# A change to a kernel

A Trainium2 kernel in raw Bass. Each change is traced through the code before it is run; then its result is given, and at the end why.

## The inputs

From the reference program:

~~~python
D_MODEL = 1024
BATCH = 1
SEQ = 512
DEPTH = 2
GRID_W = 64
CTX_LEN = 256
N_MIXERS = 2
RET_HEADS = 4
RET_QK_DIM = D_MODEL // RET_HEADS
RET_V_DIM = 2 * D_MODEL // RET_HEADS
RET_CHUNK = 128
ROPE_BASE = 10000.0
NA_HEADS = 16
NA_HEAD_DIM = D_MODEL // NA_HEADS
NA_MAX_KH = 8
NA_KW = 16
FFN_DIM = 2816
CONV_W = 3
NORM_EPS = 1e-6
kernel_name = "hybrid_retention_natten_convffn_dit"
_drawn_inputs = setup_inputs
def setup_inputs(seed: int = 0) -> dict:
    key = jax.random.key(seed)
    ks = jax.random.split(key, 24)
    f32 = jnp.float32
    n_ret = (DEPTH + 1) // 2
    n_na = DEPTH // 2
    kh = min(NA_MAX_KH, SEQ // GRID_W)
    nrm = lambda k, shape, fan_in: jax.random.normal(k, shape, f32) * fan_in ** -0.5
    hk = RET_HEADS * RET_QK_DIM
    hv = RET_HEADS * RET_V_DIM
    dlog0 = jnp.asarray(np.log(-np.log(1.0 - 2.0 ** (-5.0 - np.arange(RET_HEADS)))).astype(np.float32))
    return {
        "x": jax.random.normal(ks[0], (BATCH, SEQ, D_MODEL), f32),
        "c": jax.random.normal(ks[1], (BATCH, D_MODEL), f32),
        "ctx": jax.random.normal(ks[2], (BATCH, CTX_LEN, D_MODEL), f32),
        "c_ctx": jax.random.normal(ks[3], (D_MODEL,), f32),
        "ada_w": nrm(ks[4], (DEPTH, D_MODEL, 6 * D_MODEL), D_MODEL),
        "ada_b": 0.02 * jax.random.normal(ks[5], (DEPTH, 6 * D_MODEL), f32),
        "norm1_w": 1.0 + 0.02 * jax.random.normal(ks[6], (DEPTH, D_MODEL), f32),
        "norm2_w": 1.0 + 0.02 * jax.random.normal(ks[7], (DEPTH, D_MODEL), f32),
        "ret_w_in": nrm(ks[8], (n_ret, D_MODEL, 2 * hk + 2 * hv), D_MODEL),
        "ret_decay_fwd": dlog0[None] + 0.01 * jax.random.normal(ks[9], (n_ret, RET_HEADS), f32),
        "ret_decay_bwd": dlog0[None] + 0.01 * jax.random.normal(ks[10], (n_ret, RET_HEADS), f32),
        "ret_w_out": nrm(ks[11], (n_ret, hv, D_MODEL), hv),
        "na_w_qkv": nrm(ks[12], (n_na, D_MODEL, 3 * D_MODEL), D_MODEL),
        "na_rpb": 0.02 * jax.random.normal(ks[13], (n_na, NA_HEADS, 2 * kh - 1, 2 * NA_KW - 1), f32),
        "na_w_out": nrm(ks[14], (n_na, D_MODEL, D_MODEL), D_MODEL),
        "ffn_w_up": nrm(ks[15], (DEPTH, D_MODEL, 2 * FFN_DIM), D_MODEL),
        "ffn_conv_w": nrm(ks[16], (DEPTH, CONV_W, 2 * FFN_DIM), CONV_W),
        "ffn_conv_b": 0.02 * jax.random.normal(ks[17], (DEPTH, 2 * FFN_DIM), f32),
        "ffn_w_down": nrm(ks[18], (DEPTH, FFN_DIM, D_MODEL), FFN_DIM),
        "final_norm_w": 1.0 + 0.02 * jax.random.normal(ks[19], (D_MODEL,), f32),
    }
def setup_inputs(seed=0):
    import zlib
    import numpy as np
    out = dict(_drawn_inputs(seed))
    spreads = {}
    factors = {'norm1_w': 2.852,
     'norm2_w': 3.109,
     'na_rpb': 49.229,
     'ffn_conv_b': 3.662,
     'final_norm_w': 7.915}
    for name, (base, spread) in spreads.items():
        noise = np.random.default_rng([zlib.crc32(name.encode()), seed]).standard_normal(out[name].shape)
        drawn = base * np.exp(spread * noise) if base else spread * noise
        out[name] = __import__('jax').numpy.asarray(drawn.astype(out[name].dtype))
    for name, factor in factors.items():
        out[name] = (out[name] * factor).astype(out[name].dtype)
    return out
~~~

## The kernel

This version passes the check below. Parts that the changes do not touch are left out, as marked.

~~~python
from contextlib import ExitStack, contextmanager
import numpy as np
import concourse.bass as bass
from concourse import mybir
F32 = mybir.dt.float32
F32R = mybir.dt.float32r
ALU = mybir.AluOpType
ACT = mybir.ActivationFunctionType
P = 128
D = 1024
KC = D // P
LAT, CTX = 512, 256
TOK = LAT + CTX
ROWS, COLS = LAT // 64, 64
EPS = 1e-6
RH, RQK, RV = 4, 256, 512
VC = RV // P
TT = TOK // P
NH, ND, NKW = 16, 64, 16
# ... lines 20 to 22 left out
FC = F // P
GROUPS = (8, 8, 6)
UP_ADA, FIRST_ADA, DOWN_ADA = (1, 1, 1), (3, 3, 2), (2, 2, 2)
# ... lines 26 to 31 stand in the diff
SMALL = (("cond", 16), ("norm_w", 40), ("ada_b", 96), ("dlog", 8), ("cos_r", 8), ("sin_r", 8),
         ("cos_c", 64), ("sin_c", 64), ("conv", 2 * FC * 8), ("ident", P))
NSMALL = sum(n for _, n in SMALL)
class Tally:
    def __init__(self):
        self.base, self.n = 0, 0
    def now(self):
        return self.base + self.n if self.n else self.base
    def up(self, k=1):
        self.n += k
        return self.now()
# ... lines 43 to 53 left out
    for (t, base, n), (_, k) in zip(was, steps):
# ... lines 55 to 58 left out
    def next(self, counted=True):
# ... lines 60 to 63 left out
        before = self.taken[i].now()
        return i, full, (before if began else None), self.taken[i].up()
    def next_at(self, i, counted=True):
        turn, self.turn = self.turn, i
        got = self.next(counted)
        self.turn = turn
        return got
# ... lines 71 to 75 left out
def backbone(nc, x_in, weights, ada_first, ada, cond_rows, small_in, bias_in, masks_in, park, out):
    ctx = ExitStack()
    with ctx:
        def sem(name):
            return ctx.enter_context(nc.semaphore(name))
        def sb(name, shape, dt=F32, stack=ctx):
            return stack.enter_context(nc.sbuf_tensor(name, shape, dt))
# ... lines 83 to 86 left out
        h_hi = sb("h_hi", [P, KC, TOK], F32R)
        h_lo = sb("h_lo", [P, KC, TOK], F32R)
        raw = [sb(f"raw{i}", [P, D]) for i in range(2)]
# ... lines 90 to 92 left out
        mod = sb("mod", [P, 2, 48, 2])
        norm_a = sb("norm_a", [P, KC, 2])
        silu_c = sb("silu_c", [P, KC, 2])
        nothing = sb("nothing", [P, 1])
        ones = sb("ones", [P, P])
# ... lines 98 to 103 stand in the diff
            cols[name] = small[:, at:at + n]
            at += n
        cond = cols["cond"].rearrange("p (k c) -> p k c", c=2)
        norm_w = cols["norm_w"].rearrange("p (n k) -> p n k", k=KC)
        ada_b = cols["ada_b"].rearrange("p (l j) -> p l j", l=2)
        conv = cols["conv"].rearrange("p (l f c) -> p l f c", l=2, c=8)
        ident = cols["ident"]
        with ExitStack() as stage:
# ... lines 112 to 118 stand in the diff
                vg_hi = sb("vg_hi", [P, VC * TOK], F32R, part)
                vg_lo = sb("vg_lo", [P, VC * TOK], F32R, part)
                vo = sb("vo", [P, VC, TOK], stack=part)
                p_hi = [sb(f"p_hi{i}", [P, LAT], F32R, part) for i in range(2)]
# ... lines 123 to 126 left out
                logs = sb("logs", [P, RH, 8], stack=part)
# ... lines 128 to 134 left out
        with ExitStack() as stage:
# ... lines 136 to 143 left out
            bias = [sb(f"bias{i}", [P, 3, LAT], stack=stage) for i in range(2)]
            no_hi = sb("no_hi", [P, NP, LAT], F32R, stage)
            no_lo = sb("no_lo", [P, NP, LAT], F32R, stage)
            top = sb("top", [P, 2, 8], stack=stage)
        acc = [ctx.enter_context(nc.psum_tensor(f"acc{i}", [P, 2 * LAT], F32)) for i in range(2)]
# ... lines 149 to 161 stand in the diff
        sq_done, sq_added = sem("sq_done"), sem("sq_added")
        sums_done, root_done, diag_done, spread_done = sem("sums_done"), sem("root_done"), sem("diag_done"), sem("spread_done")
        norm_t, h_hi_done, h_lo_done = sem("norm_t"), sem("h_hi_done"), sem("h_lo_done")
        dist_ready, decay_exp = sem("dist_ready"), sem("decay_exp")
        v_used, v_full, v_hi_done, v_lo_done = sem("v_used"), sem("v_full"), sem("v_hi_done"), sem("v_lo_done")
        rope_done, qk_hi_done, qk_lo_done = sem("rope_done"), sem("qk_hi_done"), sem("qk_lo_done")
        p_hi_done, p_lo_done, pv_done, o_taken = sem("p_hi_done"), sem("p_lo_done"), sem("pv_done"), sem("o_taken")
        gate_mul, gate_hi, gate_lo = sem("gate_mul"), sem("gate_hi"), sem("gate_lo")
        conv_done, silu_done, act_mul = sem("conv_done"), sem("silu_done"), sem("act_mul")
        act_hi_done, act_lo_done = sem("act_hi_done"), sem("act_lo_done")
        rel_in, bias_done, parked = sem("rel_in"), sem("bias_done"), sem("parked")
        x_back = [sem("x_back0"), sem("x_back1")]
        n_hi_done = sem("n_hi_done")
# ... lines 175 to 188 left out
        def score_place(i, c0, n):
            at = (i % 2) * LAT + c0
            return acc[1][:, at:at + n]
        block = ctx.enter_context(nc.Block())
# ... lines 193 to 207 stand in the diff
                    sp.dma_start(raw[slot][:, :], weights[bass.ds(i * 2 + slot, 1), :, :].rearrange("a p n -> p (a n)"))\
                      .then_inc(raw_in[slot], 16)
            for k in range(KC):
                sp.wait_ge(x_ready, k + 1)
                sp.dma_start(out[:, k, :], x[:, k, 0:LAT]).then_inc(x_out, 16)
# ... lines 213 to 222 stand in the diff
            pool.wait_ge(norm_t, 2 * KC + 1)
            pool.dma_start(masks[:, :, :], masks_in).then_inc(masks_loaded, 16)
            zeros = [nv_hi[:, :, :, :].bitcast(F32), nv_lo[:, :, :, :].bitcast(F32)] + [prob[a][:, :] for a in range(QB)]
            zeros += [bias[i][:, :, :] for i in range(2)]
            for z in zeros:
                nc.gpsimd.memset(z, 0.0).then_inc(set_up, 1)
            pool.wait_ge(norm_t, 3 * KC)
# ... lines 230 to 259 left out
        def _(pe):
# ... lines 261 to 280 left out
            def product(tile, w, blocks, hi, lo, parts, ready=None):
                last = len(blocks) - 1
                for n, b in enumerate(blocks):
                    if ready is not None:
                        ready(n)
                    for m, (wt, mv) in enumerate(((w[0], hi), (w[0], lo), (w[1], hi))):
                        for c0, cn, _ in parts:
                            mm = nc.tensor.matmul(tile[:, c0:c0 + cn], wt[:, b * P:(b + 1) * P], mv[:, n, c0:c0 + cn],
                                                  start=(n == 0 and m == 0), stop=(n == last and m == 2))
                mm.then_inc(acc_full, 1)
# ... lines 291 to 311 stand in the diff
                    mm = nc.tensor.matmul(sums[:, 2 * t:2 * t + 2], ss[:, t * P:(t + 1) * P], ones[:, 0:2], start=True, stop=True)
                mm.then_inc(sums_done, 1)
            def spread_roots(parts):
                pe.wait_ge(diag_done, diags.up())
                for c0, cn, _ in parts:
                    mm = nc.tensor.matmul(spread[:, c0:c0 + cn], ones[:, :], ss[:, c0:c0 + cn], start=True, stop=True)
                mm.then_inc(spread_done, 1)
# ... lines 319 to 344 left out
            def token_values(first, ready):
# ... lines 346 to 349 left out
                for s in range(4):
                    wh, wl = next_chunk()
                    for d in range(2):
# ... lines 353 to 355 left out
                        for group, full in zip(groups, (acc_full, acc_full, v_full)):
                            for t, tile in group:
                                for m, (hs, ws) in enumerate(((h_hi, wh), (h_lo, wh), (h_hi, wl))):
                                    mm = nc.tensor.matmul(tile, hs[:, k, t * P:(t + 1) * P], ws[:, d * RV:(d + 1) * RV],
# ... lines 360 to 367 stand in the diff
                    pe.wait_ge(acc_taken[1], before)
                    pe.wait_ge(qk_lo_done, qk_split.up(4))
                elif i > 1:
                    pe.wait_ge(acc_taken[1], before - 1)
                for k0, q0, qn, c0, _, _, _ in BLOCKS[i]:
                    tile = score_place(i, c0, qn)
                    for d in range(2):
                        for m, (kt, q_left) in enumerate(((qk_hi, qk_hi), (qk_hi, qk_lo), (qk_lo, qk_hi))):
                            mm = nc.tensor.matmul(tile, kt[:, d, k0:k0 + P], q_left[:, 2 + d, q0:q0 + qn],
                                                  start=(d == 0 and m == 0), stop=(d == 1 and m == 2))
                mm.then_inc(acc_full, 1)
# ... lines 379 to 411 left out
            def out_projection(final=False):
                if not final:
                    pe.wait_ge(gate_lo, gates_split.up(VC))
                hi = vg_hi[:, :].rearrange("p (k t) -> p k t", k=VC)
                lo = vg_lo[:, :].rearrange("p (k t) -> p k t", k=VC)
                if final:
                    w = next_chunk()
                    tiles = []
                    for n0, n1 in ((0, VC - 1), (VC - 1, VC)):
                        pe.wait_ge(gate_lo, gates_split.up(n1 - n0))
                        for m in range(2):
                            if n0 == 0:
                                tiles.append(open_acc())
                            for n in range(n0, n1):
                                for p, (wt, mv) in enumerate(((w[0], hi), (w[0], lo), (w[1], hi))):
                                    for c0, cn, _ in PARTS:
                                        mm = nc.tensor.matmul(tiles[m][:, c0:c0 + cn], wt[:, (m * VC + n) * P:(m * VC + n + 1) * P],
                                                              mv[:, n, c0:c0 + cn], start=(n == 0 and p == 0),
                                                              stop=(n == VC - 1 and p == 2))
                            if n1 == VC:
                                mm.then_inc(acc_full, 1)
                for _ in range(1 if final else 0, OUT_SLOTS):
                    w = next_chunk()
                    for m in range(2):
                        product(open_acc(), w, range(m * VC, (m + 1) * VC), hi, lo, PARTS)
# ... lines 437 to 537 left out
            def pair(following):
# ... lines 539 to 583 left out
                    turn_pair_values()
                else:
# ... lines 586 to 593 stand in the diff
            with turns(pe, RH - 1, A.steps_at(*HEAD_A) + steps):
                head_front(False)
                head_attention(False)
            out_projection(True)
# ... lines 598 to 604 left out
            pe.wait_ge(set_up, 10)
# ... lines 606 to 622 left out
        def _(act):
# ... lines 624 to 626 left out
            squares_added, normed, dists, ropes, p_split, value_steps, o_left = (Tally() for _ in range(7))
            gated_chunks, gates_split, convs, products, decays = Tally(), Tally(), Tally(), Tally(), Tally()
            v_chunks, v_ends = Tally(), Tally()
            def split():
                i = slot[0]
                slot[0] = 1 - i
                act.wait_ge(raw_in[i], raws[i].up(16))
                nc.scalar.activation(w_hi[i][:, :], raw[i][:, :], ACT.Copy).then_inc(hi_split, 1)
            def wait_full():
                i, full, _, after = A.next()
                act.wait_ge(acc_full, full)
                return i, acc[i]
            def wait_after():
# ... lines 640 to 647 stand in the diff
                squares_added.up(n)
            def root(n, width):
                nc.scalar.activation(nothing[:, :], ones[:, 0:1], ACT.Sqrt)
                act.wait_ge(sums_done, roots.up())
                t = width // P
                nc.scalar.activation(rms[:, 0:t], sums[:, 0:2 * t].rearrange("p (t c) -> p t c", c=2)[:, :, 0],
                                     ACT.Sqrt, bias=EPS, scale=1.0 / n).then_inc(root_done, 1)
            def x_final():
                act.wait_ge(acc_taken[0], A.taken[0].now())
                act.wait_ge(acc_taken[1], A.taken[1].now())
            def final_square(i, after, m0, j, width):
                act.wait_ge(acc_taken[i], after)
                act.wait_ge(sq_added, squares_added.up() - 2)
# ... lines 661 to 673 stand in the diff
                                                   bias=mod[:, layer, shift + k, c:c + 1])
                    ins.then_inc(h_hi_done, 1)
            def key_hi(j):
                i, tile = wait_full()
                nc.scalar.activation(qk_hi[:, j, LAT:TOK], tile[:, LAT:TOK], ACT.Copy).then_inc(qk_hi_done, 1)
                split()
                act.wait_ge(rope_done, ropes.up())
                nc.scalar.activation(qk_hi[:, j, 0:LAT], S[2][:, 0:LAT], ACT.Copy).then_inc(qk_hi_done, 1)
# ... lines 682 to 685 left out
            def value_split():
                act.wait_ge(v_used, v_chunks.up())
                split()
            def take_values(first):
                for group, n in zip(value_groups(first), (0, 1, None)):
                    if group and n is not None:
                        wait_at(n)
                    elif group:
                        act.wait_ge(v_full, v_ends.up())
                    for t, tile in group:
# ... lines 696 to 707 stand in the diff
                nc.scalar.activation(far[:, :], dist[:, 0:640], ACT.Exp, scale=head_logs[:, 0:1], bias=head_logs[:, 2:3])\
                  .then_inc(decay_exp, 1)
                act.wait_ge(decay_exp, decays.up())
# ... lines 711 to 724 stand in the diff
            def head_attention(first):
                v0 = value_steps.now()
                def decayed(i):
                    _, _, _, after = A.next_at(1)
                    act.wait_ge(acc_taken[1], after)
                    nc.scalar.activation(p_hi[i % 2][:, :], S[i % 2][:, 0:LAT], ACT.Copy).then_inc(p_hi_done, 1)
                if first:
                    gate(0, *wait_at(0))
                decayed(0)
                decayed(1)
                if not first:
                    split()
# ... lines 737 to 741 left out
                nc.scalar.activation(vo[:, :, 0:LAT], o_ps[:, :, :], ACT.Copy).then_inc(o_taken, 1)
                i, tile = wait_at(0)
                nc.scalar.activation(vo[:, :, LAT:TOK], tile.rearrange("p (v t) -> p v t", t=CTX), ACT.Copy)\
                  .then_inc(acc_taken[0], 1)
# ... lines 746 to 761 left out
            def ffn(layer, parts, ends):
                width = parts[-1][0] + parts[-1][1]
                for n, size in enumerate(GROUPS):
# ... lines 765 to 788 left out
                    with turns(act, pairs, A.steps(2) + [(raws[0], 16), (raws[1], 16), (squares_added, 2 * last)]) as i:
                        for m in range(2):
                            t, after = wait_after()
                            split()
                            if last:
                                final_square(t, after, 2 * i + 2, m, width)
                    if pairs == 2:
                        for m in range(2):
                            t, after = wait_after()
# ... lines 798 to 815 stand in the diff
            steps += [(value_steps, 6), (o_left, 1), (gated_chunks, 4), (gates_split, 4), (v_chunks, 3), (v_ends, 1)]
            with turns(act, RH - 1, A.steps_at(*HEAD_A) + [(roots, 1)] + steps):
# ... lines 818 to 852 left out
            def take_values():
                _, tile = wait_at(1)
                nc.scalar.activation(S[2][:, 0:TOK], tile[:, 0:TOK], ACT.Copy).then_inc(acc_taken[1], 1)
                split()
# ... lines 857 to 925 left out
        def _(dve):
# ... lines 927 to 932 left out
            def step(ins):
                ins.then_inc(vec_step, 1)
                dve.wait_ge(vec_step, own_steps.up())
            def split():
                i = slot[0]
                slot[0] = 1 - i
                dve.wait_ge(hi_split, hi_splits.up())
                nc.vector.tensor_tensor(w_lo[i][:, :], raw[i][:, :], w_hi[i][:, :].bitcast(F32), ALU.subtract)\
                  .then_inc(lo_split, 1)
            def wait_full():
                i, full, _, after = A.next()
                dve.wait_ge(acc_full, full)
                return i, acc[i]
# ... lines 946 to 948 left out
            def add_squares(n, width):
                for k in range(n):
                    dve.wait_ge(sq_done, squares_made.up())
                    if k == 0:
                        ins = nc.vector.tensor_copy(ss[:, 0:width], S[0][:, 0:width])
                    else:
                        dve.wait_ge(sq_added, squares_made.now() - 1)
                        ins = nc.vector.tensor_tensor(ss[:, 0:width], ss[:, 0:width], S[k % 2][:, 0:width], ALU.add)
                    ins.then_inc(sq_added, 1)
            def add_square(j, width):
                dve.wait_ge(sq_done, squares_made.up())
                dve.wait_ge(sq_added, squares_made.now() - 1)
                nc.vector.tensor_tensor(ss[:, 0:width], ss[:, 0:width], S[j][:, 0:width], ALU.add).then_inc(sq_added, 1)
            def one_over(width):
                t = width // P
                dve.wait_ge(root_done, roots.up())
                step(nc.vector.reciprocal(rms[:, 0:t], rms[:, 0:t]))
                nc.vector.tensor_tensor(ss[:, 0:width].rearrange("p (t q) -> p t q", q=P),
                                        ident.rearrange("p (t q) -> p t q", t=1).to_broadcast([P, t, P]),
                                        rms[:, 0:t].rearrange("p (t q) -> p t q", q=1).to_broadcast([P, t, P]),
# ... lines 969 to 998 stand in the diff
                    step(nc.vector.tensor_tensor_reduce(waste[:, 0:D], ada_raw[:, :], silu_rows[:, 1, :], 1.0, 0.0, ALU.mult,
                                                        ALU.add, mod_new[:, j, 1:2]))
                nc.vector.tensor_tensor_reduce(ada_raw[:, :], ada_raw[:, :], silu_rows[:, 0, :], 1.0, 0.0, ALU.mult, ALU.add,
                                               mod_new[:, j, 0:1]).then_inc(ada_used, 1)
                ada_made.up()
            def take_ada(layer, j, n, conds=2):
                dve.wait_ge(ada_used, ada_made.now())
# ... lines 1006 to 1020 stand in the diff
                        o, a, b = (z[:, c0:c0 + cn] for z in (S[2 + k % 2], x[:, k, :], spread))
                        if by_column and c == 0:
                            o = o.rearrange("p (c r) -> p r c", r=ROWS)
                            a, b = (z.rearrange("p (r c) -> p r c", c=COLS) for z in (a, b))
                        ins = nc.vector.scalar_tensor_tensor(o, a, norm_a[:, k, c:c + 1], b, ALU.mult, ALU.mult)
                    ins.then_inc(norm_t, 1)
# ... lines 1027 to 1034 stand in the diff
                        ins = nc.vector.scalar_tensor_tensor(h_lo[:, k, c0:c0 + cn], S[2 + k % 2][:, c0:c0 + cn],
                                                             mod[:, layer, shift + k, c:c + 1],
                                                             h_hi[:, k, c0:c0 + cn].bitcast(F32), ALU.add, ALU.subtract)
                    ins.then_inc(h_lo_done, 1)
                    if k + 2 < KC:
                        dve.wait_ge(h_lo_done, h_split.up())
# ... lines 1041 to 1050 left out
            def out_projection(with_ada, first_ada=0, final=False):
                if final:
                    step(nc.vector.memset(ss[:, :], 0.0))
                own_done()
                for m in range(KC):
                    add_gated(m, 0, 16, PARTS)
                    if m % 2:
                        split()
                    if final:
                        add_square(m % 2, TOK)
                    if m % 2:
                        if m < 2 * with_ada:
                            ada_step(first_ada + m // 2, S[3])
            def rotated(j):
# ... lines 1065 to 1082 left out
                nc.vector.tensor_tensor(qk_lo[:, j, 0:LAT], S[2][:, 0:LAT], qk_hi[:, j, 0:LAT].bitcast(F32), ALU.subtract)\
                  .then_inc(qk_lo_done, 1)
# ... lines 1085 to 1088 left out
            def value_los(group):
                for t, tile in group:
                    dve.wait_ge(v_hi_done, v_hi_made.up())
                    own = slice(t * RV, (t + 1) * RV)
# ... lines 1093 to 1102 stand in the diff
                        for made in value_los(group):
                            if n == 2:
                                made.then_inc(v_lo_done, 1)
# ... lines 1106 to 1124 stand in the diff
            def head_attention(hd, first):
                def decay(i):
                    wait_at(1)
                    for _, _, qn, p0, table, c0, _ in BLOCKS[i]:
                        ins = nc.vector.scalar_tensor_tensor(S[i % 2][:, p0:p0 + qn], score_place(i, p0, qn), RQK ** -0.5,
                                                             table[:, c0:c0 + qn], ALU.mult, ALU.mult)
                    ins.then_inc(acc_taken[1], 1)
                def decayed_lo(i):
                    dve.wait_ge(p_hi_done, p_hi_made.up())
                    nc.vector.tensor_tensor(p_lo[i % 2][:, :], S[i % 2][:, 0:LAT], p_hi[i % 2][:, :].bitcast(F32),
                                            ALU.subtract).then_inc(p_lo_done, 1)
# ... lines 1136 to 1265 left out
            def pads():
                for j in range(2):
                    for c in (0, LAT + 1, TOK + 2):
# ... lines 1269 to 1286 stand in the diff
            steps += [(v_hi_made, TT), (qk_hi_made, 8), (p_hi_made, 7), (gate_hi_made, 4)]
            with turns(dve, RH - 1, A.steps_at(*HEAD_A) + [(roots, 1)] + steps) as hd:
                head_front(hd + 1, False)
# ... lines 1290 to 1421 left out
def tiled(w):
    *lead, k, m = w.shape
    n = len(lead)
    w = w.reshape(*lead, k // P, P, m // P, P)
    return w.transpose(*range(n), n + 2, n + 1, n, n + 3)
# ... lines 1427 to 1491 left out
    for first in (0, 16, 48):
# ... lines 1493 to 1505 left out
def kernel(**inputs):
    import concourse.bacc as bacc
    from concourse.bass_utils import run_bass_kernel_spmd
    a = {k: np.asarray(v) for k, v in inputs.items()}
    tokens = np.concatenate([a["x"][0], a["ctx"][0]])
    x_in = np.ascontiguousarray(by_feature(tokens).transpose(0, 2, 1))
# ... lines 1512 to 1518 stand in the diff
    cos_r, sin_r, cos_c, sin_c = rope_tables()
    parts = {
        "cond": by_feature(np.stack([a["c"][0], a["c_ctx"]])).transpose(0, 2, 1),
# ... lines 1522 to 1539 left out
~~~

## The check

Each version is built for the chip and then run in the instruction-level simulator with its race detector on. The run must end, and the outputs must be finite and agree with the reference within bounds. A version can fail by a data race, a semaphore race, a deadlock, NaN or inf, wrong values, a read of memory that it has not written, or a refusal by the build. The simulator fills memory that was never written with NaN and refuses most reads of bytes that still belong to an earlier tile.

## Change 1, to the kernel above

~~~diff
--- before.py
+++ after.py
@@ -26,6 +26,7 @@
 OUT_SLOTS = 4
 CHUNKS = RH * (12 + OUT_SLOTS) + 2 * (2 * FC + 8 * len(GROUPS)) + 3 * NP + 8
 PARTS = ((0, LAT, 0), (LAT, CTX, 1))
+PE_SHIFTS = (1, 2, 4, 6, 7)
 WIN = ((0, 24), (8, 32), (24, 32), (40, 24))
 TILES = ((0, 2), (0, 3), (1, 3), (2, 2))
 MASKS = (0, 1, 1, 2)
@@ -98,6 +99,7 @@
         ss = sb("ss", [P, TOK])
         S = [sb(f"scratch{i}", [P, 1024 if i == 3 else 896]) for i in range(4)]
         mod_new = sb("mod_new", [P, 8, 2])
+        lift = sb("lift", [P, KC])
         rms = sb("rms", [P, 8])
         at, cols = 0, {}
         for name, n in SMALL:
@@ -112,7 +114,7 @@
             ada_raw = sb("ada_raw", [P, D], stack=stage)
             silu_rows = sb("silu_rows", [P, 2, D], stack=stage)
             with ExitStack() as part:
-                ada_start = [sb(f"ada_start{i}", [P, 4, D], stack=part) for i in range(4)]
+                ada_start = [sb(f"ada_start{k}", [P, 2, D], stack=part) for k in range(KC)]
             with ExitStack() as part:
                 qk_hi = sb("qk_hi", [P, 4, TOK], F32R, part)
                 qk_lo = sb("qk_lo", [P, 4, TOK], F32R, part)
@@ -149,13 +151,17 @@
         o_ps = ctx.enter_context(nc.psum_tensor("o_ps", [P, VC, LAT], F32))
         sums = o_ps[:, 3, 0:2 * TT]
         spread = o_ps[:, 0:2, :].rearrange("p a t -> p (a t)")
+        shifts = [o_ps[:, n % 2, 2 * n:2 * n + 2] for n in range(len(PE_SHIFTS))]
         acc_full = sem("acc_full")
         acc_taken = [sem("acc_taken0"), sem("acc_taken1")]
-        const_in, x_loaded, masks_loaded = sem("const_in"), sem("x_loaded"), sem("masks_loaded")
+        const_in, masks_loaded = sem("const_in"), sem("masks_loaded")
+        x_loaded = [sem(f"x_loaded{i}") for i in range(4)]
         raw_in = [sem("raw_in0"), sem("raw_in1")]
         hi_split, lo_split = sem("hi_split"), sem("lo_split")
-        ada_start_in = [sem(f"ada_start_in{i}") for i in range(4)]
-        rows_in, ada_in, ada_used, ada_started = sem("rows_in"), sem("ada_in"), sem("ada_used"), sem("ada_started")
+        ada_start_in = [sem(f"ada_start_in{k}") for k in range(KC)]
+        rows_in, ada_in, ada_used = sem("rows_in"), sem("ada_in"), sem("ada_used")
+        rows_done, logs_done, start_rows = sem("rows_done"), sem("logs_done"), sem("start_rows")
+        shift_made, shift_taken, spread_copied, h_made = sem("shift_made"), sem("shift_taken"), sem("spread_copied"), sem("h_made")
         set_up = sem("set_up")
         cond_done = sem("cond_done")
         vec_step = sem("vec_step")
@@ -193,15 +199,15 @@
         @block.sync
         def _(sp):
             sp.dma_start(small[:, :], small_in).then_inc(const_in, 16)
+            for i in range(4):
+                sp.dma_start(x[:, 2 * i:2 * i + 2, :], x_in[:, 2 * i:2 * i + 2, :]).then_inc(x_loaded[i], 16)
             for c in range(2):
                 sp.dma_start(silu_rows[:, c, :], cond_rows[c, :].partition_broadcast(P)).then_inc(rows_in, 16)
-            for i in (2, 0, 1, 3):
-                if i == 1:
-                    sp.dma_start(x[:, :, :], x_in).then_inc(x_loaded, 16)
-                sp.dma_start(ada_start[i][:, :, :], ada_first[4 * i:4 * i + 4, :, :].rearrange("a p n -> p a n"))\
-                  .then_inc(ada_start_in[i], 16)
-            sp.dma_start(raw[0][:, :], weights[0, :, :]).then_inc(raw_in[0], 16)
-            sp.dma_start(raw[1][:, :], weights[1, :, :]).then_inc(raw_in[1], 16)
+            for k in range(KC):
+                sp.dma_start(ada_start[k][:, :, :], ada_first[2 * k:2 * k + 2, :, :].rearrange("a p n -> p a n"))\
+                  .then_inc(ada_start_in[k], 16)
+                if k in (0, 2):
+                    sp.dma_start(raw[k // 2][:, :], weights[k // 2, :, :]).then_inc(raw_in[k // 2], 16)
             with sp.Fori(1, CHUNKS // 2) as i:
                 for slot in range(2):
                     sp.wait_ge(lo_split, i * 2 + (slot - 1))
@@ -213,10 +219,11 @@
             sp.wait_ge(x_out, 16 * KC)
         @block.gpsimd
         def _(pool):
-            pool.dma_start(ada_raw[:, :], ada[0, :, :]).then_inc(ada_in, 16)
             nc.gpsimd.memset(ones[:, :], 1.0).then_inc(set_up, 1)
             nc.gpsimd.iota(dist[:, :], pattern=[[1, 896]], base=-384, channel_multiplier=-1,
                            allow_small_or_imprecise_dtypes=True).then_inc(set_up, 1)
+            pool.wait_ge(start_rows, 1)
+            pool.dma_start(ada_raw[:, :], ada[0, :, :]).then_inc(ada_in, 16)
             with pool.Fori(1, 80) as i:
                 pool.wait_ge(ada_used, i)
                 pool.dma_start(ada_raw[:, :], ada[bass.ds(i, 1), :, :].rearrange("a p n -> p (a n)")).then_inc(ada_in, 16)
@@ -291,21 +298,24 @@
             def project(hi, lo, parts, ready=None):
                 w = next_chunk()
                 product(open_acc(), w, range(KC), hi, lo, parts, ready)
-            def start_ada():
-                A.next_at(1, counted=False)
-                tile = acc[1]
-                for i in range(2):
-                    if i == 1:
-                        pe.wait_ge(set_up, 1)
-                        token_sums(KC, TOK)
-                    pe.wait_ge(ada_start_in[i], 16)
-                    for j in range(4):
-                        at = 2 * (4 * i + j)
-                        for k in range(KC):
-                            mm = nc.tensor.matmul(tile[:, at:at + 2], ada_start[i][:, j, k * P:(k + 1) * P],
-                                                  silu_c[:, k, :], start=(k == 0), stop=(k == KC - 1))
-                mm.then_inc(ada_started, 1)
+            def start():
+                pe.wait_ge(set_up, 1)
+                token_sums(KC, TOK)
                 spread_roots(PARTS)
+                pe.wait_ge(cond_done, 1)
+                shift_row(1)
+                shift_row(2)
+            def shift_row(k):
+                n = PE_SHIFTS.index(k)
+                pe.wait_ge(ada_start_in[k], 16)
+                if n == 0:
+                    pe.wait_ge(spread_copied, 1)
+                elif n > 1:
+                    pe.wait_ge(shift_taken, n - 1)
+                for j in range(KC):
+                    mm = nc.tensor.matmul(shifts[n], ada_start[k][:, 1, j * P:(j + 1) * P], silu_c[:, j, :],
+                                          start=(j == 0), stop=(j == KC - 1))
+                mm.then_inc(shift_made, 1)
             def token_sums(n, width):
                 pe.wait_ge(sq_added, squares_added.up(n))
                 for t in range(width // P):
@@ -360,8 +370,12 @@
                                                           start=(k == 0 and m == 0), stop=(last and m == 2))
                             if last and group:
                                 mm.then_inc(full, 1)
+                        if first and k == 4:
+                            shift_row(PE_SHIFTS[4])
                     if s < 3:
                         mm.then_inc(v_used, 1)
+                    if first and s < 2:
+                        shift_row(PE_SHIFTS[2 + s])
             def scores(i):
                 _, _, before, _ = A.next_at(1)
                 if i == 0:
@@ -586,8 +600,7 @@
                     pe.wait_ge(no_taken, NP + 1)
                     part(y0, 7, 8)
                     part(y1, 7, 8)
-            pe.wait_ge(cond_done, 1)
-            start_ada()
+            start()
             head_front(True)
             head_attention(True)
             steps = [(chunk, 16), (diags, 1), (squares_added, VC), (p_split, 7), (v_split, 4), (qk_split, 4), (gates_split, VC)]
@@ -640,8 +653,10 @@
                 i, full, _, after = A.next()
                 act.wait_ge(acc_full, full)
                 return i, after
-            def squares(src, n, width):
+            def squares(src, n, width, loaded=None):
                 for k in range(n):
+                    if loaded is not None and k % 2 == 0:
+                        act.wait_ge(loaded[k // 2], 16)
                     if k >= 2:
                         act.wait_ge(sq_added, squares_added.now() + k - 1)
                     nc.scalar.activation(S[k % 2][:, 0:width], src[:, k, 0:width], ACT.Square).then_inc(sq_done, 1)
@@ -661,13 +676,30 @@
                 xm = x[:, bass.ds(m0 + j, 1), 0:width].rearrange("p a t -> p (a t)")
                 nc.scalar.activation(S[j % 2][:, 0:width], xm, ACT.Square)\
                   .then_inc(sq_done, 1)
-            def norm(layer, shift, parts, rooted=False, between=None):
+            def start_norm():
+                act.wait_ge(spread_done, 1)
+                nc.scalar.activation(ss[:, :], spread[:, 0:TOK], ACT.Copy).then_inc(spread_copied, 1)
+                nc.scalar.activation(logs[:, :, 0:2], cols["dlog"].rearrange("p (h c) -> p h c", c=2), ACT.Exp)\
+                  .then_inc(logs_done, 1)
+                split()
+                for k in range(KC):
+                    act.wait_ge(norm_t, normed.up())
+                    if k >= 2:
+                        act.wait_ge(h_lo_done, k - 1)
+                    for c0, cn, c in PARTS:
+                        ins = nc.scalar.activation(S[k % 2][:, c0:c0 + cn], S[2 + k % 2][:, c0:c0 + cn], ACT.Identity,
+                                                   scale=norm_a[:, k, c:c + 1], bias=mod[:, 0, k, c:c + 1])
+                    ins.then_inc(h_made, 1)
+                    act.wait_ge(h_made, k + 1)
+                    nc.scalar.activation(h_hi[:, k, :], S[k % 2][:, 0:TOK], ACT.Copy).then_inc(h_hi_done, 1)
+                    if k == 1:
+                        split()
+                    elif k in (3, 5, 7):
+                        value_split()
+            def norm(layer, shift, parts):
                 width = TOK if len(parts) > 1 else LAT
-                if not rooted:
-                    root(D, width)
+                root(D, width)
                 for k in range(KC):
-                    if k == 6 and between is not None:
-                        between()
                     act.wait_ge(norm_t, normed.up())
                     for c0, cn, c in parts:
                         ins = nc.scalar.activation(h_hi[:, k, c0:c0 + cn], S[2 + k % 2][:, c0:c0 + cn], ACT.Identity,
@@ -696,12 +728,21 @@
                         nc.scalar.activation(vg_hi[:, t * RV:(t + 1) * RV], tile, ACT.Copy).then_inc(v_hi_done, 1)
             def head_front(first):
                 if first:
-                    value_split()
-                    value_split()
                     take_values(True)
                     split()
+                    decay_tables()
                 for j in range(4):
                     key_hi(j)
+                if not first:
+                    decay_tables()
+                    for _ in range(OUT_SLOTS):
+                        wait_full()
+                        wait_full()
+                        split()
+                    for _ in range(3):
+                        value_split()
+                    take_values(False)
+            def decay_tables():
                 act.wait_ge(dist_ready, dists.up())
                 nc.scalar.activation(near[:, :], S[0][:, :], ACT.Exp, scale=head_logs[:, 0:1]).then_inc(decay_exp, 1)
                 nc.scalar.activation(S[1][:, :], S[1][:, :], ACT.Exp, scale=head_logs[:, 1:2]).then_inc(decay_exp, 1)
@@ -711,14 +752,6 @@
                 decays.up(3)
                 nc.scalar.activation(S[0][:, 0:640], dist[:, 0:640], ACT.Exp, scale=head_logs[:, 3:4], bias=head_logs[:, 4:5])\
                   .then_inc(decay_exp, 1)
-                if not first:
-                    for _ in range(OUT_SLOTS):
-                        wait_full()
-                        wait_full()
-                        split()
-                    for _ in range(3):
-                        value_split()
-                    take_values(False)
             def gate(g, i, tile):
                 nc.scalar.activation(S[2 + g % 2][:, 0:TOK], tile[:, 0:TOK], ACT.Silu).then_inc(acc_taken[i], 1)
                 split()
@@ -798,18 +831,12 @@
                             final_square(t, after, 6, m, width)
             act.wait_ge(const_in, 16)
             nc.scalar.activation(silu_c[:, :, :], cond, ACT.Silu).then_inc(cond_done, 1)
-            nc.scalar.activation(logs[:, :, 0:2], cols["dlog"].rearrange("p (h c) -> p h c", c=2), ACT.Exp)\
-              .then_inc(cond_done, 1)
+            squares(x, KC, TOK, x_loaded)
             act.wait_ge(rows_in, 32)
-            nc.scalar.activation(silu_rows[:, :, :], silu_rows[:, :, :], ACT.Silu).then_inc(cond_done, 1)
-            A.next_at(1, counted=False)
-            act.wait_ge(x_loaded, 16)
-            squares(x, KC, TOK)
+            nc.scalar.activation(silu_rows[:, :, :], silu_rows[:, :, :], ACT.Silu).then_inc(rows_done, 1)
             act.wait_ge(set_up, 1)
             root(D, TOK)
-            for _ in range(2):
-                split()
-            norm(0, 0, PARTS, rooted=True, between=value_split)
+            start_norm()
             head_front(True)
             head_attention(True)
             steps = [(raws[0], 128), (raws[1], 128), (squares_added, VC), (dists, 1), (decays, 4), (ropes, 4), (p_split, 7)]
@@ -969,30 +996,65 @@
                                         ALU.mult).then_inc(diag_done, 1)
             def rooted():
                 dve.wait_ge(spread_done, roots.now())
-            def take_start():
-                i, _, _, _ = A.next_at(1, counted=False)
-                for j in range(KC):
-                    at = 2 + j // 4
-                    if j == 4:
-                        add_squares(KC, TOK)
-                        one_over(TOK)
-                    dve.wait_ge(ada_start_in[at], 16)
-                    place = ada_start[at][:, j % 4, :]
-                    step(nc.vector.tensor_tensor_reduce(S[3][:, :], place, silu_rows[:, 1, :], 1.0, 0.0, ALU.mult,
-                                                        ALU.add, mod_new[:, j, 1:2]))
+            def start_norm():
+                own_shift = lambda k: mod[:, 0, k, :]
+                def row(k, r, made):
+                    place = ada_start[k][:, r, :]
+                    step(nc.vector.tensor_tensor_reduce(ada_raw[:, :], place, silu_rows[:, 1, :], 1.0, 0.0, ALU.mult,
+                                                        ALU.add, mod_new[:, made, 1:2]))
                     step(nc.vector.tensor_tensor_reduce(place, place, silu_rows[:, 0, :], 1.0, 0.0, ALU.mult, ALU.add,
-                                                        mod_new[:, j, 0:1]))
-                products = [(KC, mod_new[:, :, :])]
-                products.append((0, acc[i][:, 0:2 * KC].rearrange("p (j c) -> p j c", c=2)))
-                for at, made in products:
-                    if at == 0:
-                        dve.wait_ge(ada_started, 1)
-                    ins = nc.vector.tensor_tensor(mod[:, 0, at:at + KC, :], made,
-                                                  ada_b[:, 0, at:at + KC].rearrange("p (j c) -> p j c", c=1)
-                                                  .to_broadcast([P, KC, 2]), ALU.add)
-                    if at:
-                        step(ins)
-                ins.then_inc(acc_taken[i], 1)
+                                                        mod_new[:, made, 0:1]))
+                def scale(k):
+                    dve.wait_ge(ada_start_in[k], 16)
+                    row(k, 0, k)
+                    made = nc.vector.tensor_scalar(norm_a[:, k, :], mod_new[:, k, :], lift[:, k:k + 1], norm_w[:, 0, k:k + 1],
+                                                   ALU.add, ALU.mult)
+                    if k == KC - 1:
+                        made.then_inc(start_rows, 1)
+                def shift(k):
+                    if k in PE_SHIFTS:
+                        n = PE_SHIFTS.index(k)
+                        dve.wait_ge(shift_made, n + 1)
+                        nc.vector.tensor_scalar(own_shift(k), shifts[n], ada_b[:, 0, k:k + 1], None, ALU.add)\
+                          .then_inc(shift_taken, 1)
+                    else:
+                        made = (k + KC // 2) % KC
+                        row(k, 1, made)
+                        nc.vector.tensor_scalar(own_shift(k), mod_new[:, made, :], ada_b[:, 0, k:k + 1], None, ALU.add)
+                def rooted_x(k):
+                    nc.vector.tensor_tensor(S[2 + k % 2][:, 0:TOK], x[:, k, :], ss[:, :], ALU.mult).then_inc(norm_t, 1)
+                def low(k):
+                    dve.wait_ge(h_hi_done, h_hi_made.up())
+                    nc.vector.tensor_tensor(h_lo[:, k, :], S[k % 2][:, 0:TOK], h_hi[:, k, :].bitcast(F32), ALU.subtract)\
+                      .then_inc(h_lo_done, 1)
+                step(nc.vector.tensor_scalar(lift[:, :], ada_b[:, 0, KC:2 * KC], 1.0, None, ALU.add))
+                add_squares(KC, TOK)
+                dve.wait_ge(rows_done, 1)
+                scale(0)
+                one_over(TOK)
+                shift(0)
+                split()
+                dve.wait_ge(spread_copied, 1)
+                rooted_x(0)
+                for k in range(1, KC):
+                    scale(k)
+                    shift(k)
+                    rooted_x(k)
+                    low(k - 1)
+                    if k in (2, 4, 6):
+                        split()
+                low(KC - 1)
+                split()
+                normed.up(KC)
+                h_split.up(KC)
+            def start_logs():
+                dve.wait_ge(set_up, 2)
+                dve.wait_ge(logs_done, 1)
+                step(nc.vector.tensor_scalar(logs[:, :, 0:2], logs[:, :, 0:2], -1.0, None, ALU.mult))
+                nc.vector.tensor_scalar(logs[:, :, 2:3], logs[:, :, 0:1], 512.0, None, ALU.mult)
+                nc.vector.tensor_scalar(logs[:, :, 3:4], logs[:, :, 1:2], -1.0, None, ALU.mult)
+                nc.vector.tensor_scalar(logs[:, :, 4:5], logs[:, :, 1:2], 256.0, None, ALU.mult)
+                step(nc.vector.memset(logs[:, :, 5:8], 0.0))
             def ada_step(j, waste, conds=2):
                 dve.wait_ge(ada_in, ada_loads.up(16))
                 if conds == 2:
@@ -1006,15 +1068,14 @@
                 step(nc.vector.tensor_tensor(mod[:, layer, bass.ds(j, n), 0:conds], mod_new[:, 0:n, 0:conds],
                                              ada_b[:, layer, bass.ds(j, n)].rearrange("p (j c) -> p j c", c=1)
                                              .to_broadcast([P, n, conds]), ALU.add))
-            def norm(layer, which, shift, parts, by_column, inverted=False, between=None):
+            def norm(layer, which, shift, parts, by_column):
                 width = TOK if len(parts) > 1 else LAT
                 n = len(parts)
                 own_done()
                 step(nc.vector.scalar_tensor_tensor(
                     norm_a[:, :, 0:n], mod[:, layer, shift + KC:shift + 2 * KC, 0:n], 1.0,
                     norm_w[:, which, :].rearrange("p (k c) -> p k c", c=1).to_broadcast([P, KC, n]), ALU.add, ALU.mult))
-                if not inverted:
-                    one_over(width)
+                one_over(width)
                 rooted()
                 def scaled(k):
                     for c0, cn, c in parts:
@@ -1027,8 +1088,6 @@
                 scaled(0)
                 scaled(1)
                 for k in range(KC):
-                    if k == 5 and between is not None:
-                        between()
                     dve.wait_ge(norm_t, normed.up())
                     dve.wait_ge(h_hi_done, h_hi_made.up())
                     for c0, cn, c in parts:
@@ -1093,10 +1152,6 @@
                     yield nc.vector.tensor_tensor(vg_lo[:, own], tile, vg_hi[:, own].bitcast(F32), ALU.subtract)
             def head_front(hd, first):
                 if first:
-                    dve.wait_ge(h_lo_done, h_split.now())
-                    split()
-                    ada_step(0, S[3])
-                    split()
                     for n, group in enumerate(value_groups(True)):
                         if n < 2:
                             wait_at(n)
@@ -1106,19 +1161,27 @@
                         if n < 2:
                             made.then_inc(acc_taken[n], 1)
                     split()
+                    start_logs()
+                    decay_tables(hd)
+                    ada_step(0, S[3])
+                    decay_ready()
                 for j in range(4):
                     rotated(j)
                     if first:
                         ada_step(1 + j, S[3])
                     elif j % 2 == 0:
                         ada_step(j // 2, S[3])
+                if not first:
+                    decay_tables(hd)
+                    out_projection(3, 2)
+                    for s in range(3):
+                        split()
+                    decay_ready()
+            def decay_tables(hd):
                 nc.vector.tensor_copy(head_logs[:, :], logs[:, bass.ds(hd, 1), :].rearrange("p a c -> p (a c)"))
                 nc.vector.tensor_scalar(S[0][:, :], dist[:, :], 0.0, None, ALU.max)
                 nc.vector.tensor_scalar(S[1][:, :], dist[:, :], -1.0, 0.0, ALU.mult, ALU.max).then_inc(dist_ready, 1)
-                if not first:
-                    out_projection(3, 2)
-                    for s in range(3):
-                        split()
+            def decay_ready():
                 dve.wait_ge(decay_exp, decays.up(4))
                 nc.vector.tensor_tensor(near[:, :], near[:, :], S[1][:, :], ALU.mult)
                 step(nc.vector.tensor_tensor(far[:, :], far[:, :], S[0][:, 0:640], ALU.add))
@@ -1269,18 +1332,7 @@
                         ins = nc.vector.memset(u[j][:, c:c + 1], 0.0)
                 ins.then_inc(conv_done, 1)
             dve.wait_ge(const_in, 16)
-            dve.wait_ge(cond_done, 3)
-            step(nc.vector.tensor_scalar(logs[:, :, 0:2], logs[:, :, 0:2], -1.0, None, ALU.mult))
-            nc.vector.tensor_scalar(logs[:, :, 2:3], logs[:, :, 0:1], 512.0, None, ALU.mult)
-            nc.vector.tensor_scalar(logs[:, :, 3:4], logs[:, :, 1:2], -1.0, None, ALU.mult)
-            nc.vector.tensor_scalar(logs[:, :, 4:5], logs[:, :, 1:2], 256.0, None, ALU.mult)
-            step(nc.vector.memset(logs[:, :, 5:8], 0.0))
-            take_start()
-            dve.wait_ge(x_loaded, 16)
-            for _ in range(2):
-                split()
-            dve.wait_ge(set_up, 2)
-            norm(0, 0, 0, PARTS, False, inverted=True, between=split)
+            start_norm()
             head_front(0, True)
             head_attention(0, True)
             steps = [(ada_loads, 128), (hi_splits, 16), (own_steps, 19), (squares_made, VC), (ada_made, 8), (decays, 4)]
@@ -1512,7 +1564,8 @@
     weights = weight_stream(a["ret_w_in"][0], a["ret_w_out"][0], a["na_w_qkv"][0], a["na_w_out"][0],
                             a["ffn_w_up"], a["ffn_w_down"])
     ada = np.ascontiguousarray(a["ada_w"].transpose(0, 2, 1)).reshape(96, P, D)
-    ada_first = np.concatenate([tiled(a["ada_w"][0, :, :D]).reshape(KC, P, D), ada[KC:2 * KC]])
+    turned = tiled(a["ada_w"][0, :, :D]).reshape(KC, P, D)
+    ada_first = np.stack([z for k in range(KC) for z in (ada[KC + k], turned[k] if k in PE_SHIFTS else ada[k])])
     norm_w = np.stack([a["norm1_w"][0], a["norm1_w"][1], a["norm2_w"][0], a["norm2_w"][1], a["final_norm_w"]])
     taps = np.concatenate([a["ffn_conv_w"], a["ffn_conv_b"][:, None]], 1)
     taps = taps.reshape(2, 4, 2, FC, P).transpose(4, 0, 3, 2, 1)
~~~

### Trace

1. Hunks in order.
- `PE_SHIFTS = (1, 2, 4, 6, 7)` and the SBUF tile `lift` [P, 8] are new.
- `ada_start` goes from four [P, 4, D] tiles to eight [P, 2, D].
- New PSUM views `shifts[n]` are columns 2n:2n+2 of `o_ps` bank n % 2. `x_loaded` becomes four semaphores and `ada_start_in` eight; `ada_started` goes; seven new ones arrive.
- sync: x is loaded in four pieces, rows and `raw` in a new order. gpsimd: the first `ada_raw` load waits for `start_rows`.
- PE: `start`, `shift_row`, and three shift rows inside `token_values`.
- ACT: `squares` takes `loaded`, `start_norm` is new, `decay_tables` moves.
- DVE: `start_norm`, `start_logs`, `decay_tables`, `decay_ready`. Host: `ada_first` is interleaved.

2. Host layout. Slot 2k is `ada[KC + k]`, the scale row; slot 2k+1 is `turned[k]` for PE rows, else `ada[k]`. `ada_start[k][:, 0]` is therefore scale and `[:, 1]` shift. PE takes `[:, 1, j*P:(j+1)*P]` against `silu_c[:, j, :]`, the contraction of the removed `start_ada`. DVE rows dot with `silu_rows`. For `lift`, `ada_b[:, 0, KC:2*KC] + 1` gives (raw + b + 1) * norm_w, the old `norm_a`. Shift gets raw + `ada_b[:, 0, k]`. Then h = x * inverse root * norm_a + shift, which is the same value. `mod[:, 0, 8:16]` is no longer written; its printed reader for layer 0 was the removed `norm(0, 0, 0, ...)`.

3. Are the new operands legal? `shifts[n]` is fp32 [P, 2] read by DVE with an SBUF pointer scalar, so it is one PSUM input. `tensor_scalar` in `scale` has two [P, 1] fp32 scalars of one dtype. The ACT copy of `spread[:, 0:TOK]` covers two banks; the Trainium skill's advanced page says that trn2 reads several banks in one instruction.

4. PSUM banks. PE writes `spread` in banks 0 and 1; ACT copies it and increments `spread_copied`. `shift_row(1)` has n = 0 and waits `spread_copied` 1; n = 1 follows in PE order. For n = 2, `wait_ge(shift_taken, 1)` means that shift 0 of bank 0 was read. n = 3 waits 2 and protects bank 1; n = 4 waits 3 and protects bank 0 again. DVE takes in order 1, 2, 4, 6, 7, matching n. No read by DVE meets a PE write in its bank. Each row has its own start/stop group, so clearing the bank's bits harms no open group in banks 0 and 1.

5. Do the third group's value tiles share these banks? `value_groups` is left out. In the previous version DVE read `spread` up to k = 7 in `scaled`, while PE already accumulated values for small k; that use of banks 0 and 1 overlapped in the same way. A clash would need those tiles in banks 0 or 1, and no printed line puts them there. `sums`, in bank 3, is read by `root` before `spread_done`, which precedes any h.

6. Startup waits. ACT: squares need only x and `sq_added`; then `rows_done`; `root` waits `sums_done`. DVE: `add_squares`, `rows_done`, `scale(0)`, `one_over`, `shift(0)`, `split`. PE: `token_sums`, then `spread_roots` on `diag_done`. ACT then copies, makes logs and splits, so DVE's first split gets `hi_split` 1. There is no cycle. `ss` is rewritten by ACT after `spread_done`, when PE has read the diagonals, and DVE reads it after `spread_copied`.

7. The loop, with DVE trip k doing scale, shift, `rooted_x(k)`, `low(k-1)`.
Trip 1 needs `shift_made` 1; trip 2 needs 2; both come from `start`. After trip 2, h_lo 0 and 1 exist. PE's s = 0 uses these, taking k as 2s + d (the line setting k is left out), then makes row 4 (`shift_made` 3).
Trip 4 takes it and `low(3)` frees s = 1, then row 6 (4). Trip 5's `low(4)` frees k = 4, then row 7 (5), before trip 7. Trip 6 takes row 6, trip 7 row 7. Rows 4, 6 and 7 come in PE order only behind products of h already released.

8. Weight splits. ACT splits after logs, at k = 1, and by `value_split` at k = 3, 5, 7, waiting `v_used` 1, 2, 3. DVE splits before the loop, in trips 2, 4, 6 and at the end: five against five, equal to the old 2 + 1 + 2. `v_used` 1 needs s = 0, satisfied by trip 2 and `lo_split` 1. DVE's trip 4 split needs ACT's k = 3 split, which needs `norm_t` 4 from trip 3 and `v_used` 1. Trip 6 needs `v_used` 2, whose last input is `low(3)` in trip 4. The final split needs `v_used` 3, from `low(5)` in trip 6. Closed without a cycle. In `token_values`, `mm` stays its own, since `shift_row` has a local `mm`.

9. Scratch reuse. `rooted_x(2)` rewrites `S[2]`; `low(0)` waited `h_hi_done` 1, after ACT read `S[2]`. The same distance of two holds to k = 7. ACT at k = 2 rewrites `S[0]` after `h_lo_done` 1; at k = 7 it waits 6, which is `low(5)`. ACT's read-back of `S[k % 2]` is fenced by `wait_ge(h_made, k + 1)`. The last squares in `S[0]`/`S[1]` were consumed before `sums_done`.

10. DVE to DVE reads. `row` steps both reductions, so `mod_new` is complete before `tensor_scalar`. Borrowed slots for k = 0, 3, 5 are 4, 7, 1: slots 4 and 7 are read before their own scale rows, and slot 1 after `scale(1)` used it. `norm_a` and `mod` reach ACT behind `norm_t`, incremented by a later DVE instruction; VectorE's queue is strict FIFO by the Trainium skill's PSUM page.

11. `ada_raw` as waste. The last waste row is `scale(7)`, as 7 is a PE shift; its final instruction increments `start_rows`. Only then does gpsimd load, so `ada_step(0)` meets `ada_in` 16 untouched.

12. Overlay. `ada_start` is 8 x 2 x 4096 = 65536 bytes, as before. `vg_hi` covers bytes 24576 to 36864, over tiles 3 and 4. ACT writes it after `acc_full`, which PE raises after h_lo 7; DVE's rows and PE's shift rows come earlier. `logs` was written beside loading tiles of this same total before. Each tile's load is waited by `scale(k)`. `lift` adds only 32 bytes.

13. Head front. The first head makes decay tables before keys. `start_logs` waits `set_up` 2 and `logs_done`, and steps before `head_logs` is copied. `dist_ready` gates ACT; `decay_ready` waits four exponentials and ends with a step before `rotated` may reuse scratch. Later heads keep the old sequence on both engines, so the 19 steps per trip stand.

14. Tallies. All three `A.next_at(1, counted=False)` calls are removed along with DVE's `acc_taken` increment, so counts stay matched. acc[1]'s first use now has `before` None, as acc[0] already had. `normed` and `h_split` rise by 8, equal to the real increments. `cond_done` is now 1, and only PE's printed wait of 1 remains.

15. Weighing: no order is missing in the printed lines and no wait is unreachable. The riskiest access is the reuse of `o_ps` banks 0 and 1 by shift rows, closed by `pe.wait_ge(shift_taken, n - 1)` and `spread_copied`. The residue is the unseen value tile placement and the unseen opening of acc[1]. The forecast is a pass.

Verdict before the run: it passes the check (chance of passing: 84 in 100).

### Result

The version failed with a data race.

~~~text
RaceCondition: Single-core race (core 0)
WRITE(scratch2) without proper synchronization with prior op READ(scratch2) which is DVE instruction #153, but this WRITE is only synchronized with DVE instructions through #151.
Prior Instruction I-7084 : DVE TensorTensor wait:S[qk_hi_done]>=8 out=[dt.float32r@qk_lo_set+2304:[[3072, 128], [1, 512]]] in=[dt.float32@scratch2_set:[[896, 128], [1, 512]], dt.float32@qk_hi_set+2304:[[3072, 128], [1, 512]]] op=AluOpType.subtract  update:S[qk_lo_done]++1
Current Instruction I-5425 : ACT Activation wait:S[acc_full]>=7 out=[dt.float32@scratch2_set:[[896, 128], [1, 768]]] in=[dt.float32@acc0_set:[[1024, 128], [1, 768]], 0, 1, 0] func=ActivationFunctionType.Silu  update:S[acc_taken0]++1
~~~

## Trying a fix

ACT's write of `scratch2` is `gate(0, ...)` in `head_attention(True)`: the seventh `acc_full`, after two value groups and four keys. DVE #153 is the `qk_lo` subtraction of `rotated(3)`: 2304 = 3 * 768, and it still reads `S[2][:, 0:LAT]`. ACT's last `rope_done` wait precedes `qk_hi_done` 8, hence that subtraction. Before the change `act.wait_ge(dist_ready, dists.up())` followed the four keys and ordered ACT behind DVE's `rotated(3)`. The new first branch calls `decay_tables()` before the keys, so that cover is gone; later heads keep it. The gate must wait for the subtraction. PE's `qk_split.up(4)` shows four `qk_lo_done` per head. Waiting for 4 before the first gate supplies exactly this and keeps the early tables. `S[3]` is used by `gate(1)`, likely after `decayed(0)`, whose wait covers `ada_step(4, S[3])`.

~~~diff
--- before.py
+++ after.py
@@ -763,4 +763,5 @@
                     nc.scalar.activation(p_hi[i % 2][:, :], S[i % 2][:, 0:LAT], ACT.Copy).then_inc(p_hi_done, 1)
                 if first:
+                    act.wait_ge(qk_lo_done, 4)
                     gate(0, *wait_at(0))
                 decayed(0)
~~~

The fourth `qk_lo_done` comes from the very DVE instruction named as the prior read, so the Silu can no longer overtake it. DVE needs only `qk_hi_done` 8 for it, which ACT raises before this wait, so no cycle arises. Later increments come from the same DVE queue and are ordered after the four counted. No tally changes. The remaining risk is another access that leaned on the moved `dist_ready`, in lines left out. Chance of passing: 86 in 100.

The patched version passed the check.

The run confirms that the race is gone; the patched version was not run on a chip. The patch cures the fault: the fourth `qk_lo_done` is raised by the subtraction that still reads `S[2]`, so the first gate gets no more order than it needs. The early decay tables stay. That `gate(1)` comes after `decayed(0)` rests on left-out lines, as the try says with "likely". The printed lines show no other place to mend.

## Why change 1 failed

The deciding rule is that engines run in parallel unless a semaphore orders them, and unsynchronised access to the same memory is a real hazard on a chip; it comes from the Trainium skill's architecture overview. How often the gate would win there is not run. PE's own `qk_lo_done` wait stands in `scores(0)`, and evidently does not precede the first gate's product.

The trace in hindsight. Step 13 went wrong. It checked that "`decay_ready` waits four exponentials and ends with a step before `rotated` may reuse scratch", which looks forward from the moved block only. What the block had guarded behind it was not asked. The printed pair `S[2][:, 0:LAT], qk_hi[:, j, 0:LAT]` in `rotated` and `S[2 + g % 2]` in `gate`, with g = 0, shows the clash.

Step 9 stopped scratch reuse at the norm loop, and step 15's "no order is missing in the printed lines" was therefore false.

The split counts, overlay bytes and shift-row banks recount correctly.

To carry over. When a block with a cross-engine wait is moved earlier, list the buffers that the wait also protected for the code after its old place, and find another wait for each access that loses its order: a next write must come after the last reader and writer, and a next read after the last writer.
